# A change to a kernel

A Trainium2 kernel in raw Bass. Each change is traced through the code before it is run; then its result is given, and at the end why.

## The inputs

From the reference program:

~~~python
D_MODEL = 1024
BATCH = 1
SEQ = 1024
DEPTH = 1
N_META = 16
EPS = 1e-6
MLA_HEADS = 8
MLA_NOPE = 64
MLA_ROPE = 32
MLA_V = 64
Q_LORA = 384
KV_LORA = 256
ROPE_BASE = 10000.0
Q_BLOCK = 128
MLA_WIDTH = MLA_HEADS * MLA_V
HG_HEADS = 4
HG_DK = 128
HG_DV = 128
HG_CHUNK = 64
HG_FWIDTH = HG_HEADS * HG_DK
HG_WIDTH = HG_HEADS * HG_DV
N_GROUPS = 8
EXPERTS_PER_GROUP = 8
N_EXPERTS = N_GROUPS * EXPERTS_PER_GROUP
TOP_K = 2
D_EXPERT = 256
MOE_BLOCK = 128
IN_SIZES = (Q_LORA, KV_LORA, MLA_ROPE, HG_FWIDTH, HG_FWIDTH, HG_WIDTH, HG_WIDTH, D_MODEL, D_MODEL)
D_IN = sum(IN_SIZES)
kernel_name = 'hybrid_mla_hgrn2_hiermoe_block'
_drawn_inputs = setup_inputs
def setup_inputs(seed: int = 0) -> dict:
    key = jax.random.key(seed)
    ks = jax.random.split(key, 24)
    f32 = jnp.float32
    def nrm(k, shape, scale):
        return jax.random.normal(k, shape, f32) * scale
    def gain(k, shape):
        return 1.0 + 0.02 * jax.random.normal(k, shape, f32)
    return {
        'x': nrm(ks[0], (BATCH, SEQ, D_MODEL), 1.0),
        'meta_tokens': nrm(ks[1], (N_META, D_MODEL), 1.0),
        'attn_norm': gain(ks[2], (DEPTH, D_MODEL)),
        'w_in': nrm(ks[3], (DEPTH, D_MODEL, D_IN), D_MODEL ** -0.5),
        'q_norm': gain(ks[4], (DEPTH, Q_LORA)),
        'w_uq': nrm(ks[5], (DEPTH, Q_LORA, MLA_HEADS * (MLA_NOPE + MLA_ROPE)), Q_LORA ** -0.5),
        'kv_norm': gain(ks[6], (DEPTH, KV_LORA)),
        'w_ukv': nrm(ks[7], (DEPTH, KV_LORA, MLA_HEADS * (MLA_NOPE + MLA_V)), KV_LORA ** -0.5),
        'lb_table': nrm(ks[8], (DEPTH + 1, HG_FWIDTH), 0.5),
        'hg_norm': gain(ks[9], (DEPTH, HG_WIDTH)),
        'w_br_mla': nrm(ks[10], (DEPTH, MLA_WIDTH, D_MODEL), MLA_WIDTH ** -0.5),
        'w_br_hgrn': nrm(ks[11], (DEPTH, HG_WIDTH, D_MODEL), HG_WIDTH ** -0.5),
        'b_gate': nrm(ks[12], (DEPTH, 2, D_MODEL), 0.02),
        'w_out': nrm(ks[13], (DEPTH, D_MODEL, D_MODEL), D_MODEL ** -0.5),
        'ffn_norm': gain(ks[14], (DEPTH, D_MODEL)),
        'w_group': nrm(ks[15], (DEPTH, D_MODEL, N_GROUPS), D_MODEL ** -0.5),
        'b_group': nrm(ks[16], (DEPTH, N_GROUPS), 0.01),
        'w_route': nrm(ks[17], (DEPTH, D_MODEL, N_EXPERTS), D_MODEL ** -0.5),
        'b_route': nrm(ks[18], (DEPTH, N_EXPERTS), 0.01),
        'w1': nrm(ks[19], (DEPTH, N_EXPERTS, D_MODEL, D_EXPERT), D_MODEL ** -0.5),
        'w3': nrm(ks[20], (DEPTH, N_EXPERTS, D_MODEL, D_EXPERT), D_MODEL ** -0.5),
        'w2': nrm(ks[21], (DEPTH, N_EXPERTS, D_EXPERT, D_MODEL), D_EXPERT ** -0.5),
        'final_norm': gain(ks[22], (D_MODEL,)),
    }
def setup_inputs(seed=0):
    import zlib
    import numpy as np
    out = dict(_drawn_inputs(seed))
    spreads = {}
    factors = {'attn_norm': 3.287,
     'q_norm': 8.0,
     'kv_norm': 8.0,
     'hg_norm': 15.547,
     'b_gate': 6.649,
     'b_group': 36.88,
     'b_route': 39.944,
     'final_norm': 7.975,
     'ffn_norm': 8.0,
     'w_group': 2.729,
     'w_route': 2.915,
     'w1': 2.715}
    for name, (base, spread) in spreads.items():
        noise = np.random.default_rng([zlib.crc32(name.encode()), seed]).standard_normal(out[name].shape)
        drawn = base * np.exp(spread * noise) if base else spread * noise
        out[name] = __import__('jax').numpy.asarray(drawn.astype(out[name].dtype))
    for name, factor in factors.items():
        out[name] = (out[name] * factor).astype(out[name].dtype)
    return out
~~~

## The kernel

This version passes the check below. Parts that the changes do not touch are left out, as marked.

~~~python
from contextlib import ExitStack
import numpy as np
import concourse.bass as bass
from concourse import mybir
F32 = mybir.dt.float32
F32R = mybir.dt.float32r
I32 = mybir.dt.int32
U32 = mybir.dt.uint32
ACT = mybir.ActivationFunctionType
ALU = mybir.AluOpType
AX = mybir.AxisListType
P = 128
D = 1024
DK = D // P
SEQ = 1024
TT = SEQ // P
# ... lines 17 to 32 left out
GROUPS, PER_GROUP, EXPERTS, DE = 8, 8, 64, 256
ROWS = 4
SLOTS = 1024
CAP = 64
NBUF = 7
XB = 3
PAIRS = EXPERTS // 2
AHEAD = 3
LEAST = -3.0e38
SKIP = 4096.0
THIRDS = [(0, 352), (352, 352), (704, NT - 704)]
SWAP = [(i + ROPE // 2) % ROPE for i in range(ROPE)]
class Steps:
    def __init__(self, eng, sem):
        self.eng, self.sem, self.base, self.k = eng, sem, 0, 0
    def mark(self, ins):
        ins.then_inc(self.sem, 1)
        self.k += 1
    def link(self, ins):
        self.mark(ins)
        self.eng.wait_ge(self.sem, self.base + self.k)
    def now(self):
        return self.base + self.k
    def enter(self, i, per):
        self.outer, self.per = self.base + self.k, per
        self.base, self.k = self.outer + i * per, 0
    def leave(self, n):
        assert self.k == self.per, (self.k, self.per)
        self.base, self.k = self.outer + n * self.per, 0
class Ctx:
    def __init__(self, a, out):
        self.x, self.meta_tokens, self.attn_norm, self.w_in = a["x"], a["meta_tokens"], a["attn_norm"], a["w_in"]
        self.q_norm, self.w_uq, self.kv_norm, self.w_ukv = a["q_norm"], a["w_uq"], a["kv_norm"], a["w_ukv"]
        self.lb_table, self.hg_norm, self.b_gate = a["lb_table"], a["hg_norm"], a["b_gate"]
        self.w_br_mla, self.w_br_hgrn, self.w_out = a["w_br_mla"], a["w_br_hgrn"], a["w_out"]
        self.ffn_norm, self.w_group, self.b_group = a["ffn_norm"], a["w_group"], a["b_group"]
        self.w_route, self.b_route, self.final_norm = a["w_route"], a["b_route"], a["final_norm"]
# ... lines 70 to 72 left out
def semaphores(nc, phase):
    made = []
    def clear():
        nc.clear_and_free_semaphores(made)
        nc.all_engine_barrier()
    phase.callback(clear)
    def sem(name):
        made.append(nc.alloc_semaphore(name=name))
        return made[-1]
    return sem
# ... lines 83 to 87 left out
def mm3(pe, out, lh, ll, rh, rl, start, stop):
    pe.matmul(out, lh, rh, start=start, stop=False)
    pe.matmul(out, lh, rl, start=False, stop=False)
    return pe.matmul(out, ll, rh, start=False, stop=stop)
def phase_project(nc, g):
    NCH = SEQ // CH
    NB = 2 * DK
    with ExitStack() as ph:
        sb = lambda n, s, d=F32: ph.enter_context(nc.sbuf_tensor(n, s, d))
        sem = semaphores(nc, ph)
        w = [sb(f"h_w{b}", [P, DK, P]) for b in range(2)]
        wh = [sb(f"h_wh{b}", [P, DK, P], F32R) for b in range(2)]
        wl = [sb(f"h_wl{b}", [P, DK, P], F32R) for b in range(2)]
# ... lines 101 to 121 left out
        right = lambda n, sh: g.qkv.enter_context(nc.sbuf_tensor(n, sh, F32, side="right"))
# ... lines 123 to 127 left out
        square, gain = d1[:, 0:SEQ], gt[0][:, :]
# ... lines 129 to 132 left out
        x_in = [sem(f"h_x_in{b}") for b in range(4)]
        gain_in, meta_in, cst_in, bias_in = sem("h_gain_in"), sem("h_meta_in"), sem("h_cst_in"), sem("h_bias_in")
        sum_ok, root_ok, u_ok, u_tr, uh_ok, ul_ok = (sem("h_sum_ok"), sem("h_root_ok"), sem("h_u_ok"), sem("h_u_tr"),
                                                     sem("h_uh_ok"), sem("h_ul_ok"))
        consts, cst, lb_ok, dv = sem("h_consts"), sem("h_cst"), sem("h_lb_ok"), sem("h_dv")
        w_in = [sem(f"h_w_in{b}") for b in range(2)]
        wh_ok, wl_ok, mm = sem("h_wh_ok"), sem("h_wl_ok"), sem("h_mm")
        sig_f, f_ok, lf_ok, b_ok, vt_ok, sig_q, q_ok, sig_g, g_ok = (
            sem("h_sig_f"), sem("h_f_ok"), sem("h_lf_ok"), sem("h_b_ok"), sem("h_vt_ok"), sem("h_sig_q"), sem("h_q_ok"),
            sem("h_sig_g"), sem("h_g_ok"))
        e_ok, m_ok, vtr, v_ok, ktr, kdn_ok, s0_mm, s0_ok = (
            sem("h_e_ok"), sem("h_m_ok"), sem("h_vtr"), sem("h_v_ok"), sem("h_ktr"), sem("h_kdn_ok"), sem("h_s0_mm"),
            sem("h_s0_ok"))
# ... lines 146 to 156 left out
        block = ph.enter_context(nc.Block())
        w_src = g.w_in[0].rearrange("(p j) n -> p j n", j=DK)
# ... lines 159 to 162 left out
        bank = lambda i, a=0, n=512, rows=P: g.ps[0:rows, i * 512 + a:i * 512 + a + n]
# ... lines 164 to 177 left out
        ORDER = [0, TT, 1, 2, 3, 4, 5, 6, 7]
        place = lambda t: (META, 0) if t == TT else (P, META + t * P)
# ... lines 180 to 200 left out
            def load_x(n):
                rows, col = place(ORDER[n])
                if rows == META:
                    sp.dma_start(x[xbuf(n)][0:META, :], g.meta_tokens).then_inc(x_in[xbuf(n)], 16)
                else:
                    sp.dma_start(x[xbuf(n)], g.x[0, col - META:col - META + P, :]).then_inc(x_in[xbuf(n)], 16)
            def load_w(J):
                kind, r = JOBS[J]
                flat = w[J % 2][:, :, :].rearrange("p j n -> p (j n)")
                if kind == "p":
                    sp.dma_start(w[J % 2][:, :, 0:ROPE], w_src[:, :, C_KPE:C_KPE + ROPE]).then_inc(w_in[J % 2], 16)
                elif kind in COL:
                    sp.dma_start(w[J % 2][:, :, :], w_src[:, :, COL[kind] + r * P:COL[kind] + (r + 1) * P]).then_inc(w_in[J % 2], 16)
                elif kind in "VK":
                    part = kv_src[:, :, :, NOPE:P] if kind == "V" else kv_src[:, :, :, 0:NOPE]
                    for j in range(2):
                        sp.dma_start(flat[:, j * 512:(j + 1) * 512].rearrange("p (h c) -> p h c", h=HEADS),
                                     part[:, j, :, :]).then_inc(w_in[J % 2], 16)
                else:
                    part = q_src[:, :, :, NOPE:QH] if kind == "R" else q_src[:, :, 4 * r:4 * r + 4, 0:NOPE]
                    size = HEADS * ROPE
                    for j in range(3):
                        sp.dma_start(flat[:, j * size:(j + 1) * size].rearrange("p (h c) -> p h c", h=part.shape[2]),
                                     part[:, j, :, :]).then_inc(w_in[J % 2], 16)
# ... lines 225 to 452 left out
        def _(dve):
# ... lines 454 to 470 left out
            def low(J):
                dve.wait_ge(wh_ok, J + 1)
                dve.tensor_tensor(used(wl, J), used(w, J), used(wh, J).bitcast(F32), ALU.subtract).then_inc(wl_ok, 1)
# ... lines 474 to 576 left out
            def rotated_q(n):
# ... lines 578 to 590 left out
                ins = dve.tensor_tensor(rope_q[r][:, cols], rope_q[r][:, cols], turned_q[:, cols], ALU.add)
# ... lines 592 to 866 left out
def phase_attention(nc, g):
    with ExitStack() as ph:
        sb = lambda n, s, d=F32: ph.enter_context(nc.sbuf_tensor(n, s, d))
        sem = semaphores(nc, ph)
# ... lines 871 to 873 left out
        rest_p, rest_T = sb("t_rest_p", [P, NT]), sb("t_rest_T", [P, TT + 1, P])
# ... lines 875 to 879 left out
        pa_ok, pb_ok, pc_ok = sem("t_pa_ok"), sem("t_pb_ok"), sem("t_pc_ok")
# ... lines 881 to 891 stand in the diff
        groups = lambda i: [list(range(a, min(a + 4, i + 1))) for a in range(0, i + 1, 4)]
        steps = [(n, i) for n in range(PAIRS) for i in range(TT)]
        g_before = [sum(len(groups(i)) for _, i in steps[:k]) for k in range(len(steps) + 1)]
# ... lines 895 to 898 left out
        turned = lambda k, n, m: g.ps[:, (T_BANK + k) * 512:(T_BANK + k) * 512 + n * P].rearrange(
# ... lines 900 to 906 left out
        br = [a[0].rearrange("(j p) n -> p j n", p=P) for a in (g.w_br_mla, g.w_br_hgrn)]
        @block.sync
        def _(sp):
            def load_w(f):
                src = br[1][:, :, FILL[f] * P:(FILL[f] + 1) * P] if f < DK else br[0][:, :, (f - DK) * P:(f - DK + 1) * P]
                sp.dma_start(g.br_w[f % 2][:, :, :], src).then_inc(w_in[f % 2], 16)
# ... lines 913 to 918 left out
            for h in range(HEADS):
# ... lines 920 to 925 stand in the diff
                if f < DK - 2:
                    sp.wait_ge(f_ok, 2 * f + 2)
                    sp.dma_start(g.gates[D + FILL[f] * P:D + (FILL[f] + 1) * P, :], g.br_gate[f % 2][:, 1, :]).then_inc(stored[f % 2], 16)
# ... lines 929 to 931 left out
            for b in range(2):
# ... lines 933 to 938 stand in the diff
            def expo(k, b):
# ... lines 940 to 949 left out
            def high(k):
                n, i = steps[k]
                c, m = out_cols(i)
                act.wait_ge(o_mm, k // 2 + 1)
                act.activation(g.omTh[:, n, c:c + m], g.ps[:, O_BANK * 512:O_BANK * 512 + m], ACT.Copy).then_inc(oh_ok, 1)
# ... lines 955 to 963 left out
            for k, (n, i) in enumerate(steps):
                if k and i % 2 == 0 and k != BREAK + 1:
                    high(k - 1)
                for gi in range(len(groups(i))):
                    copy(k, 0, gi, pa_ok)
# ... lines 969 to 974 stand in the diff
                    act.wait_ge(p_tr[REST], 1)
                    act.activation(rest_T[:, 0:4, :], turned(0, 4, P), ACT.Copy).then_inc(pr_ok, 1)
# ... lines 977 to 1011 left out
            def low(k):
                n, i = steps[k]
                c0, m = out_cols(i)
                dve.wait_ge(oh_ok, k // 2 + 1)
                dve.tensor_tensor(g.omTl[:, n, c0:c0 + m], g.ps[:, O_BANK * 512:O_BANK * 512 + m],
                                  g.omTh[:, n, c0:c0 + m].bitcast(F32), ALU.subtract).then_inc(ol_ok, 1)
# ... lines 1018 to 1178 left out
def expert_loaders(g):
    up = [a[0].rearrange("e (p j) f -> p e j f", j=DK) for a in (g.w1, g.w3)]
    down = g.w2[0].rearrange("e (j p) n -> p e j n", j=2)
    def load_up(eng, e, b):
        for r in range(2):
            eng.dma_start(g.r13[b][:, r, :, :], up[r][:, bass.ds(e, 1), :, :].rearrange("p a j f -> p (a j) f")
                          ).then_inc(g.w_up_in[b], 16)
    def load_down(eng, e, b):
# ... lines 1187 to 1303 stand in the diff
                                   sb("f_not8", [P, 8]), sb("f_sel", [P, 8, 8]))
        ex8, sc, warm = sb("f_ex8", [P, 8]), sb("f_sc", [P, 16]), sb("f_warm", [P, 1])
        V = [sb(f"f_V{b}", [P, 2, 3, EXPERTS]) for b in range(2)]
        Ms = [sb(f"f_Ms{b}", [P, EXPERTS]) for b in range(2)]
        Pm = sb("f_Pm", [P, 2, P])
# ... lines 1309 to 1320 stand in the diff
            sem("f_rt_ok"), sem("f_u_ok"))
        h_tr, hT_ok, lg_mm, lg_ok, eg_ok, d_ok, ed_ok, M_ok, ga_ok, Vt_ok, Vg_ok = (
            sem("f_h_tr"), sem("f_hT_ok"), sem("f_lg_mm"), sem("f_lg_ok"), sem("f_eg_ok"), sem("f_d_ok"), sem("f_ed_ok"),
            sem("f_M_ok"), sem("f_ga_ok"), sem("f_Vt_ok"), sem("f_Vg_ok"))
        rk_mm, P_ok, oh_mm, cum_ok, slot_ok, rows_ok, warm_ok, dv, rec_out = (
            sem("f_rk_mm"), sem("f_P_ok"), sem("f_oh_mm"), sem("f_cum_ok"), sem("f_slot_ok"), sem("f_rows_ok"),
# ... lines 1327 to 1340 stand in the diff
                sp.wait_ge(h_ok, 2 * t + 2)
                sp.dma_start(g.h[t * P:(t + 1) * P, :], x[t % 2][:, :]).then_inc(h_out[t % 2], 16)
# ... lines 1343 to 1366 stand in the diff
                    sp.wait_ge(h_tr, 2 * t + 2)
# ... lines 1368 to 1391 stand in the diff
                      allow_small_or_imprecise_dtypes=True).then_inc(cst, 1)
            pool.iota(tok[:, :], pattern=[[P, TT]], base=-int(SKIP), channel_multiplier=1,
                      allow_small_or_imprecise_dtypes=True).then_inc(cst, 1)
# ... lines 1395 to 1398 left out
            pool.wait_ge(rec_z, 1)
            pool.iota(g.rec[:, :, :, 0], pattern=[[2 * P, TT], [1, 2]], base=0, channel_multiplier=2,
                      allow_small_or_imprecise_dtypes=True).then_inc(rec_z, 1)
# ... lines 1402 to 1410 stand in the diff
                settle(pool, g)
                for c in range(2):
                    pool.indirect_dma_start(out=g.table, out_offset=bass.IndirectOffsetOnAxis(ap=g.slot[:, t, c:c + 1], axis=0),
# ... lines 1414 to 1419 stand in the diff
            settle(pool, g)
            for i in range(XB - 1):
                pool.indirect_dma_start(out=xr[i], out_offset=None, in_=g.u2,
                                        in_offset=bass.IndirectOffsetOnAxis(ap=g.src[:, i:i + 1], axis=0),
                                        bounds_check=SEQ - 1, oob_is_err=False).then_inc(xr_in[i], 16)
# ... lines 1425 to 1434 stand in the diff
                               accum_out=st[:, q:q + 1]).then_inc(ss_ok, 1)
            def root(t):
                act.wait_ge(ss_ok, 2 * t + 2)
                act.wait_ge(s0_ok, t + 1)
                act.activation(st[:, 3:4], st[:, 1:2], ACT.Sqrt, scale=1.0 / D, bias=st[:, 2:3]).then_inc(rt_ok, 1)
            def turned(t, q):
# ... lines 1441 to 1444 left out
            def table(t, func, n):
                if 2 * t + n:
                    act.wait_ge(warm_ok, 2 * t + n)
                act.activation(warm[:, :], g.eps[:, :], func).then_inc(warm_ok, 1)
# ... lines 1449 to 1453 left out
            def valued(t):
                one = V[t % 2]
# ... lines 1456 to 1458 left out
                for k in range(2):
                    act.activation(one[:, k, 0, :], one[:, k, 2, :], ACT.Copy, scale=tok[:, t:t + 1]).then_inc(Vt_ok, 1)
                act.wait_ge(ga_ok, t + 1)
                for k in range(2):
# ... lines 1463 to 1468 stand in the diff
                    turned(t, 0)
                square(t, 1)
                root(t)
                if t < TT - 1:
                    turned(t, 0)
# ... lines 1474 to 1489 stand in the diff
                dve.wait_ge(w_mm, 2 * t + q + 1)
                cols = slice(q * 512, (q + 1) * 512)
                dve.tensor_tensor(x[t % 2][:, cols], x[t % 2][:, cols], bank(2 * (t % 2) + q), ALU.add).then_inc(h_ok, 1)
            def first_sum(t):
                dve.wait_ge(ss_ok, 2 * t + 1)
                if t:
                    dve.wait_ge(rt_ok, t)
                dve.tensor_scalar(st[:, 2:3], st[:, 0:1], 1.0 / D, EPS, ALU.mult, ALU.add).then_inc(s0_ok, 1)
# ... lines 1498 to 1539 left out
            def place(t):
                M = V[t % 2]
                dve.wait_ge(rk_mm, t + 1)
                for k in range(2):
                    ins = dve.scalar_tensor_tensor(out=tmp[:, :], in0=M[:, k, 2, :], scalar=1.0, in1=RK, op0=ALU.mult,
                                                   op1=ALU.mult, accum_out=rank[:, k:k + 1])
                    c.link(ins)
                if t:
                    dve.wait_ge(oh_mm, t)
                for k in range(2):
                    dve.tensor_scalar(Pm[:, k, :], io128[:, :, :].rearrange("p a s -> p (a s)"), rank[:, k:k + 1], None,
                                      ALU.is_equal).then_inc(P_ok, 1)
                dve.tensor_tensor(Mcum[:, :], Mcum[:, :], Ms[t % 2][:, :], ALU.add).then_inc(cum_ok, 1)
# ... lines 1553 to 1568 stand in the diff
                scaled(t)
# ... lines 1570 to 1589 left out
        def tensor(pe):
# ... lines 1591 to 1596 stand in the diff
                for j in range(4 * (n % 2), 4 * (n % 2) + 4):
                    last = mm3(pe, bank(2 * b + q), mh[b][:, j, :], ml[b][:, j, :], g.woh[:, j, q * 512:(q + 1) * 512],
# ... lines 1599 to 1601 left out
            def turn(t, q):
# ... lines 1603 to 1605 left out
                for j in range(4):
                    last = pe.transpose(bank(4 + q, j * P, P), x[t % 2][:, (4 * q + j) * P:(4 * q + j + 1) * P], g.ident[:, :])
# ... lines 1608 to 1659 left out
def experts_part(nc, g, sem):
    HALF = DE // 2
    LATE = (SLOTS // CAP - 1) * EXPERTS
    with ExitStack() as here:
        sb = lambda n, s, d=F32: here.enter_context(nc.sbuf_tensor(n, s, d))
# ... lines 1665 to 1671 stand in the diff
        y_out = [sem(f"m_y_out{b}") for b in range(XB)]
        x_tr, xT_ok, up_mm, sig_ok, prod_ok, hid_ok = (sem("m_x_tr"), sem("m_xT_ok"), sem("m_up_mm"), sem("m_sig_ok"),
                                                       sem("m_prod_ok"), sem("m_hid_ok"))
        h_tr, hT_ok, dn_mm, y_ok = sem("m_h_tr"), sem("m_hT_ok"), sem("m_dn_mm"), sem("m_y_ok")
# ... lines 1676 to 1688 left out
        gain, square = g.r2[1][:, 0, :], g.r2[1][:, 1, :]
        pair = [wide(3 + t // 2)[:, t % 2 * 2 * D:t % 2 * 2 * D + 2 * D].rearrange("p (c d) -> p c d", c=2) for t in range(TT)]
        h_in, gain_in, stored = sem("z_h_in"), sem("z_gain_in"), sem("z_stored")
        pair_in = [sem(f"z_pair_in{t}") for t in range(TT)]
        first_ok, sum_ok, ss_ok, rt_ok, rc_ok, o_ok = (sem("z_first_ok"), sem("z_sum_ok"), sem("z_ss_ok"), sem("z_rt_ok"),
                                                       sem("z_rc_ok"), sem("z_o_ok"))
        y_src = g.y.rearrange("(t c) d -> t c d", c=2)
        bank = lambda i, a=0, n=512, r0=0, r1=P: g.ps[r0:r1, i * 512 + a:i * 512 + a + n]
        late_bank = lambda i, a=0, n=512, rows=P: g.ps[0:rows, i * 512 + a:i * 512 + a + n]
        turned = lambda i, n: late_bank(i, 0, n * CAP).rearrange("p (j t) -> p j t", j=n)
# ... lines 1699 to 1785 left out
        def scalar(act):
# ... lines 1787 to 1794 left out
            for e in range(EXPERTS + 1):
# ... lines 1796 to 1800 left out
                if e >= 1:
# ... lines 1802 to 1807 stand in the diff
                                       bank(Y_BANK + (e + 1) % 2, 0, 512, CAP * q, CAP * (q + 1)), ACT.Copy,
                                       scale=g.gate[CAP * q:CAP * (q + 1), e - 1:e]).then_inc(y_ok, 1)
            def late(k, e, c):
# ... lines 1811 to 1922 left out
def phase_experts(nc, g):
# ... lines 1924 to 1933 stand in the diff
        def _(pool):
            first[1](pool)
# ... lines 1936 to 1941 stand in the diff
        def _(dve):
            first[3](dve)
# ... lines 1944 to 1955 stand in the diff
    g.table = nc.dram_tensor("slots", [EXPERTS * SLOTS, ROWS], F32, kind="Internal").ap()
    with ExitStack() as keep:
        g.most = keep.enter_context(nc.sbuf_tensor("most", [P, 1], I32))
        g.ident = keep.enter_context(nc.sbuf_tensor("ident", [P, P], F32))
# ... lines 1960 to 1965 left out
        g.ps = keep.enter_context(nc.psum_tensor("ps", [P, 8 * 512], F32))
        left = lambda st, n, sh, d=F32: st.enter_context(nc.sbuf_tensor(n, sh, d))
# ... lines 1968 to 1970 left out
        g.uTh = g.uT.enter_context(nc.sbuf_tensor("uTh", [P, DK, NT], F32R, side="right"))
        g.uTl = g.uT.enter_context(nc.sbuf_tensor("uTl", [P, DK, NT], F32R, side="right"))
        with ExitStack() as g.qkv:
# ... lines 1974 to 1977 left out
            g.br_w = [left(ring, f"br_w{b}", [P, 4, P]) for b in range(2)]
            g.br_wh = [left(ring, f"br_wh{b}", [P, 4, P], F32R) for b in range(2)]
# ... lines 1980 to 2022 stand in the diff
# ... lines 2023 to 2042 left out
~~~

## The check

Each version is built for the chip and then run in the instruction-level simulator with its race detector on. The run must end, and the outputs must be finite and agree with the reference within bounds. A version can fail by a data race, a semaphore race, a deadlock, NaN or inf, wrong values, a read of memory that it has not written, or a refusal by the build. The simulator fills memory that was never written with NaN and refuses most reads of bytes that still belong to an earlier tile. The race detector takes semaphore waits and drains, with what follows from them, as order. Queue order serves between TensorE's matmuls and transposes, except in the row-tile case below; on another engine it does not order a compute instruction's write after an earlier compute instruction's read, whatever the distance. It also counts as data races, when nothing orders them, two engines on one PSUM bank and 32-partition quadrant, reads included; two matmuls from different row tiles of one tiling mode into one bank and quadrant; and two Pool instructions in which different Q7 cores both read or both write the same 16 partitions, the cores being counted from each operand's start partition. A wait on an engine's compute instruction covers its earlier compute instructions. Most reads of SBUF or PSUM bytes last written under another tensor's name are refused, padding included.

## Change 1, to the kernel above

~~~diff
--- before.py
+++ after.py
@@ -881,11 +881,13 @@
         pr_ok, o_mm, oh_ok, ol_ok, dv = sem("t_pr_ok"), sem("t_o_mm"), sem("t_oh_ok"), sem("t_ol_ok"), sem("t_dv")
         ro_mm, rh_ok, rl_ok = sem("t_ro_mm"), sem("t_rh_ok"), sem("t_rl_ok")
         w_in, gate_in, stored = ([sem(f"t_{n}{b}") for b in range(2)] for n in ("w_in", "gate_in", "stored"))
+        table_ok, table_out = sem("t_table_ok"), sem("t_table_out")
         m_gate_in, wh_ok, wl_ok, f_mm, f_ok = sem("t_m_gate_in"), sem("t_wh_ok"), sem("t_wl_ok"), sem("t_f_mm"), sem("t_f_ok")
         block = ph.enter_context(nc.Block())
         PAIRS, REST = HEADS // 2, 2
         S_BANK, T_BANK, O_BANK, R_BANK, RO_BANK, F_BANK = (0, 2), 4, 6, 0, 3, 7
         BREAK = TT - 1
+        TABLE_PARTS = EXPERTS * SLOTS * ROWS // P // SLOTS
         FILL = list(range(2, DK)) + [0, 1]
         rows = lambda i: P - META if i == 0 else P
         qcol = lambda i: 0 if i == 0 else P * i - META
@@ -920,6 +922,10 @@
                 sp.dma_start(mask_r[h * META:(h + 1) * META, :], g.mask[0:META, 0:META]).then_inc(mask_in, 16)
             for n in range(2):
                 sp.dma_start(g.br_gate[n][:, 0, :], g.gates[n * P:(n + 1) * P, :]).then_inc(m_gate_in, 16)
+            sp.wait_ge(table_ok, 1)
+            for n in range(TABLE_PARTS):
+                sp.dma_start(g.table.rearrange("(p s) r -> p (s r)", p=P)[:, n * SLOTS:(n + 1) * SLOTS],
+                             rest_p[:, 0:SLOTS]).then_inc(table_out, 16)
             for f in range(DK):
                 sp.wait_ge(wl_ok, f + 1)
                 load_w(f + 2)
@@ -933,6 +939,7 @@
                 sp.wait_ge(w_in[b], 16 * (DK // 2 + 1))
         @block.gpsimd
         def _(pool):
+            pool.memset(rest_p[:, 0:SLOTS], SKIP).then_inc(table_ok, 1)
             pool.memset(rest_q[:, :, :], 0.0).then_inc(zeroed, 1)
         @block.scalar
         def _(act):
@@ -969,6 +976,7 @@
                 copy(k, 1, 0, pb_ok)
                 if k == BREAK:
                     act.wait_ge(mx_ok[REST], 1)
+                    act.wait_ge(table_out, 16 * TABLE_PARTS)
                     act.activation(rest_p[:, :], rest_score(0, NT), ACT.Exp, bias=negmax[:, REST:REST + 1],
                                    accum_out=total[:, REST:REST + 1]).then_inc(exp_ok[REST], 1)
                     high(k)
@@ -1187,117 +1195,105 @@
         eng.dma_start(g.r2[b][:, :, :], down[:, bass.ds(e, 1), :, :].rearrange("p a j n -> p (a j) n")
                       ).then_inc(g.w_down_in[b], 16)
     return load_up, load_down
-def phase_merge(nc, g):
-    with ExitStack() as ph:
-        sb = lambda n, s, d=F32: ph.enter_context(nc.sbuf_tensor(n, s, d))
-        sem = semaphores(nc, ph)
-        w, wh, wl = g.br_w, g.br_wh, g.br_wl
-        gate = g.br_gate + [sb(f"e_gate{b}", [P, 2, SEQ]) for b in range(2, 4)]
-        m = [sb(f"e_m{b}", [P, SEQ]) for b in range(2)]
-        wo = [sb(f"e_wo{b}", [P, 2, D]) for b in range(2)]
-        wo_in = [sem(f"e_wo_in{b}") for b in range(2)]
-        woh_ok, wol_ok = sem("e_woh_ok"), sem("e_wol_ok")
-        w_in = [sem(f"e_w_in{b}") for b in range(2)]
-        gate_in = [sem(f"e_gate_in{b}") for b in range(4)]
-        stored = [sem(f"e_stored{b}") for b in range(2)]
-        wh_ok, wl_ok, mm_ok, m_ok, dv = sem("e_wh_ok"), sem("e_wl_ok"), sem("e_mm_ok"), sem("e_m_ok"), sem("e_dv")
-        block = ph.enter_context(nc.Block())
-        bank = lambda i: g.ps[:, i * 512:(i + 1) * 512]
-        w_src = g.w_br_mla[0].rearrange("(j p) n -> p j n", p=P)
-        wo_src = g.w_out[0].rearrange("(j p) n -> p j n", p=P)
-        @block.sync
-        def _(sp):
-            def load_w(n):
-                if n >= 3:
-                    sp.wait_ge(wl_ok, n - 2)
-                sp.dma_start(w[n % 2][:, :, :], w_src[:, :, n * P:(n + 1) * P]).then_inc(w_in[n % 2], 16)
-            def load_gates(n):
-                if n >= 4:
-                    sp.wait_ge(m_ok, n - 3)
-                for r in range(2):
-                    sp.dma_start(gate[n % 4][:, r, :], g.gates[n * P + r * D:(n + 1) * P + r * D, :]).then_inc(gate_in[n % 4], 16)
-            def store(n):
-                sp.wait_ge(m_ok, n + 1)
-                sp.dma_start(g.merged[n * P:(n + 1) * P, :], m[n % 2][:, :]).then_inc(stored[n % 2], 16)
-            def load_out(n):
-                if n >= 2:
-                    sp.wait_ge(wol_ok, n - 1)
-                sp.dma_start(wo[n % 2][:, :, :], wo_src[:, 2 * n:2 * n + 2, :]).then_inc(wo_in[n % 2], 16)
-            load_w(2)
-            load_gates(2)
-            load_out(0)
-            load_w(3)
-            load_gates(3)
-            load_out(1)
-            for n in range(DK):
-                store(n)
-                if n + 4 < DK:
-                    load_w(n + 4)
-                    load_gates(n + 4)
-                if n in (1, 2):
-                    load_out(n + 1)
-            for b in range(2):
-                sp.wait_ge(stored[b], 16 * (DK // 2))
-        @block.scalar
-        def _(act):
-            def high(n):
-                if n >= 2:
-                    act.wait_ge(mm_ok, 2 * (n - 1))
-                    act.wait_ge(w_in[n % 2], 16 * ((n - 2) // 2) + 16)
-                act.activation(wh[n % 2][:, :, :], w[n % 2][:, :, :], ACT.Copy).then_inc(wh_ok, 1)
-            def high_out(n):
-                act.wait_ge(wo_in[n % 2], 16 * (n // 2) + 16)
-                act.activation(g.woh[:, 2 * n:2 * n + 2, :], wo[n % 2][:, :, :], ACT.Copy).then_inc(woh_ok, 1)
-            high(1)
-            for n in range(2, DK):
-                high(n)
-                if n < 6:
-                    high_out(n - 2)
-        @block.vector
-        def _(dve):
-            c = Steps(dve, dv)
-            def low(n):
-                dve.wait_ge(wh_ok, n)
-                dve.tensor_tensor(wl[n % 2][:, :, :], w[n % 2][:, :, :], wh[n % 2][:, :, :].bitcast(F32),
-                                  ALU.subtract).then_inc(wl_ok, 1)
-            low(1)
-            for n in range(DK):
-                if n >= 2:
-                    dve.wait_ge(gate_in[n % 4], 32 * ((n - 2) // 4) + 32)
-                    dve.wait_ge(stored[n % 2], 16 * (n // 2))
-                for q in range(2):
-                    dve.wait_ge(mm_ok, 2 * n + q + 1)
-                    cols = slice(q * 512, (q + 1) * 512)
-                    c.mark(dve.tensor_tensor(m[n % 2][:, cols], gate[n % 4][:, 0, cols], bank(2 * (n % 4) + q), ALU.mult))
-                if n + 2 < DK:
-                    low(n + 2)
-                dve.wait_ge(dv, c.now())
-                dve.tensor_tensor(m[n % 2][:, :], m[n % 2][:, :], gate[n % 4][:, 1, :], ALU.add).then_inc(m_ok, 1)
-                if n < 4:
-                    dve.wait_ge(woh_ok, n + 1)
-                    dve.tensor_tensor(g.wol[:, 2 * n:2 * n + 2, :], wo[n % 2][:, :, :],
-                                      g.woh[:, 2 * n:2 * n + 2, :].bitcast(F32), ALU.subtract).then_inc(wol_ok, 1)
-        @block.tensor
-        def _(pe):
-            for n in range(DK):
-                if n:
-                    pe.wait_ge(wl_ok, n)
-                if n >= 4:
-                    pe.wait_ge(m_ok, n - 3)
-                for q in range(2):
-                    cols = slice(q * 512, (q + 1) * 512)
-                    for j in range(4):
-                        last = mm3(pe, bank(2 * (n % 4) + q), wh[n % 2][:, j, :], wl[n % 2][:, j, :],
-                                   g.omTh[:, j, cols], g.omTl[:, j, cols], j == 0, j == 3)
-                    last.then_inc(mm_ok, 1)
+def merge_part(nc, g, sem):
+    w, wh, wl, wo, M = g.br_w, g.br_wh, g.br_wl, g.wo_raw, g.M
+    wo_in = [sem(f"e_wo_in{b}") for b in range(2)]
+    woh_ok, wol_ok = sem("e_woh_ok"), sem("e_wol_ok")
+    w_in = [sem(f"e_w_in{b}") for b in range(2)]
+    gate_in = [sem(f"e_gate_in{n}") for n in range(DK)]
+    wh_ok, wl_ok, mm_ok, g_ok, m_ok = sem("e_wh_ok"), sem("e_wl_ok"), sem("e_mm_ok"), sem("e_g_ok"), sem("e_m_ok")
+    g.m_ok, g.wol_ok, g.mm_ok = m_ok, wol_ok, mm_ok
+    bank = lambda i: g.ps[:, i * 512:(i + 1) * 512]
+    w_src = g.w_br_mla[0].rearrange("(j p) n -> p j n", p=P)
+    wo_src = g.w_out[0].rearrange("(j p) n -> p j n", p=P)
+    other = [g.br_gate[n][:, 1, :] for n in range(2)]
+    gate = [g.br_gate[0][:, 0, :], g.br_gate[1][:, 0, :], g.h_tile[0][:, :], g.h_tile[1][:, :],
+            g.br_gate[0][:, 0, :], g.br_gate[1][:, 0, :], other[0], other[1]]
+    ORDER = [(n, q) for n in range(DK - 2) for q in range(2)] + [(n, q) for q in range(2) for n in (DK - 2, DK - 1)]
+    done = lambda n, q: ORDER.index((n, q)) + 1
+    def sync(sp):
+        def load_w(n):
+            if n >= 3:
+                sp.wait_ge(wl_ok, n - 2)
+            sp.dma_start(w[n % 2][:, :, :], w_src[:, :, n * P:(n + 1) * P]).then_inc(w_in[n % 2], 16)
+        def load_gates(n):
+            if n >= 4:
+                sp.wait_ge(m_ok, done(n - 4, 1) if n < 6 else done(n - 6, 1))
+            sp.dma_start(gate[n], g.gates[n * P:(n + 1) * P, :]).then_inc(gate_in[n], 16)
+            for q in range(2):
+                sp.dma_start(M[q][:, n, :], g.gates[D + n * P:D + (n + 1) * P, q * 512:(q + 1) * 512]).then_inc(gate_in[n], 16)
+        def load_out(n):
+            if n >= 2:
+                sp.wait_ge(wol_ok, n - 1)
+            sp.dma_start(wo[n % 2][:, :, :], wo_src[:, 2 * n:2 * n + 2, :]).then_inc(wo_in[n % 2], 16)
+        load_w(2)
+        load_out(0)
+        load_gates(2)
+        load_w(3)
+        load_gates(3)
+        load_out(1)
+        load_gates(4)
+        load_w(4)
+        load_gates(6)
+        load_out(2)
+        load_gates(5)
+        load_w(5)
+        load_gates(7)
+        load_out(3)
+        load_w(6)
+        load_w(7)
+    def scalar(act):
+        def high(n):
+            if n >= 2:
+                act.wait_ge(mm_ok, done(n - 2, 1))
+                act.wait_ge(w_in[n % 2], 16 * ((n - 2) // 2) + 16)
+            act.activation(wh[n % 2][:, :, :], w[n % 2][:, :, :], ACT.Copy).then_inc(wh_ok, 1)
+        def high_out(n):
+            act.wait_ge(wo_in[n % 2], 16 * (n // 2) + 16)
+            act.activation(g.woh[:, 2 * n:2 * n + 2, :], wo[n % 2][:, :, :], ACT.Copy).then_inc(woh_ok, 1)
+        high(1)
+        for n in range(2, DK):
+            high(n)
+            if n < 6:
+                high_out(n - 2)
+    def tensor(pe):
+        for n, q in ORDER:
+            if n:
+                pe.wait_ge(wl_ok, n)
+            if n >= 4:
+                pe.wait_ge(m_ok, done(n - 4, q))
+            cols = slice(q * 512, (q + 1) * 512)
+            for j in range(4):
+                last = mm3(pe, bank(2 * (n % 4) + q), wh[n % 2][:, j, :], wl[n % 2][:, j, :], g.omTh[:, j, cols],
+                           g.omTl[:, j, cols], j == 0, j == 3)
+            last.then_inc(mm_ok, 1)
+    def merge_piece(dve, n, q):
+        cols = slice(q * 512, (q + 1) * 512)
+        one = gate[n][:, cols]
+        if n >= 2:
+            dve.wait_ge(gate_in[n], 48)
+        dve.wait_ge(mm_ok, done(n, q))
+        dve.tensor_tensor(one, one, bank(2 * (n % 4) + q), ALU.mult).then_inc(g_ok, 1)
+        dve.wait_ge(g_ok, done(n, q))
+        dve.tensor_tensor(M[q][:, n, :], one, other[n][:, cols] if n < 2 else M[q][:, n, :], ALU.add).then_inc(m_ok, 1)
+    def merge_split(dve, n):
+        for m in ((1, 2) if n == 0 else (n + 2,)):
+            dve.wait_ge(wh_ok, m)
+            dve.tensor_tensor(wl[m % 2][:, :, :], w[m % 2][:, :, :], wh[m % 2][:, :, :].bitcast(F32), ALU.subtract).then_inc(wl_ok, 1)
+        if n < 4:
+            dve.wait_ge(woh_ok, n + 1)
+            dve.tensor_tensor(g.wol[:, 2 * n:2 * n + 2, :], wo[n % 2][:, :, :], g.woh[:, 2 * n:2 * n + 2, :].bitcast(F32),
+                              ALU.subtract).then_inc(wol_ok, 1)
+    g.merge_piece, g.merge_split = merge_piece, merge_split
+    return sync, scalar, tensor
 def output_part(nc, g, sem):
     with ExitStack() as here:
-        m, mh, ml, x = g.m, g.mh, g.ml, g.h_tile
+        mh, ml, x = g.mh, g.ml, g.h_tile
+        merged = lambda t: g.M[t // 4][:, :, t % 4 * P:t % 4 * P + P]
         sb = lambda n, s, d=F32: here.enter_context(nc.sbuf_tensor(n, s, d))
         gain, hT = g.norm_gain, g.hT
         u, junk = sb("f_u", [P, D]), sb("f_junk", [P, 512])
         R = GROUPS + EXPERTS
-        FILLS = EXPERTS * SLOTS * ROWS // P // SLOTS
         wr, br, gT = sb("f_wr", [P, DK, R]), sb("f_br", [P, R]), sb("f_gT", [P, DK])
         st = sb("f_stat", [P, 4])
         lg, top, idx, not8, sel = (sb("f_lg", [P, R]), sb("f_top", [P, 2, 8]), sb("f_idx", [P, 2, 8], U32),
@@ -1309,12 +1305,10 @@
         Mcum, tmp, rank = sb("f_Mcum", [P, EXPERTS]), sb("f_tmp", [P, EXPERTS]), sb("f_rank", [P, 2])
         io8, io128, tok, upper = sb("f_io8", [P, 8]), sb("f_io128", [P, 2, EXPERTS]), sb("f_tok", [P, TT]), sb("f_upper", [P, P])
         srcf = sb("f_srcf", [P, PAIRS])
-        fill, xr, xr_in = g.fill, g.xrow, g.x_in
-        cst_in, cst, z_ok, rec_z, fill_ok, filled = (sem("f_cst_in"), sem("f_cst"), sem("f_z_ok"), sem("f_rec_z"),
-                                                     sem("f_fill_ok"), sem("f_filled"))
-        m_in = [sem(f"f_m_in{b}") for b in range(2)]
+        xr, xr_in = g.xrow, g.x_in
+        cst_in, cst, z_ok, rec_z = sem("f_cst_in"), sem("f_cst"), sem("f_z_ok"), sem("f_rec_z")
         x_in = [sem(f"f_x_in{b}") for b in range(2)]
-        h_out = [sem(f"f_h_out{b}") for b in range(2)]
+        h_out = g.h_out = [sem(f"f_h_out{b}") for b in range(2)]
         u_out = sem("f_u_out")
         mh_ok, ml_ok, wr_ok, w_mm, h_ok, ss_ok, s0_ok, rt_ok, u_ok = (
             sem("f_mh_ok"), sem("f_ml_ok"), sem("f_wr_ok"), sem("f_w_mm"), sem("f_h_ok"), sem("f_ss_ok"), sem("f_s0_ok"),
@@ -1327,14 +1321,9 @@
             sem("f_warm_ok"), sem("f_dv"), sem("f_rec_out"))
         g.rec_out, g.most_ok = rec_out, sem("f_most_ok")
         bank = lambda i, a=0, n=512: g.ps[:, i * 512 + a:i * 512 + a + n]
-        m_src = g.merged.rearrange("(j p) t -> p j t", p=P)
         LG = lambda t: bank(6 if t < TT - 1 else 0, 0, R)
         RK, LISTS = bank(6, P, EXPERTS), lambda a, n: bank(7, a, n)
         def sync(sp):
-            def load_m(t):
-                if t >= 2:
-                    sp.wait_ge(ml_ok, t - 1)
-                sp.dma_start(m[t % 2][:, :, :], m_src[:, :, t * P:(t + 1) * P]).then_inc(m_in[t % 2], 16)
             def load_x(t):
                 sp.dma_start(x[t % 2][:, :], g.x[0, t * P:(t + 1) * P, :]).then_inc(x_in[t % 2], 16)
             def store_h(t):
@@ -1343,24 +1332,15 @@
             def store_u(t):
                 sp.wait_ge(u_ok, t + 1)
                 sp.dma_start(g.u2[t * P:(t + 1) * P, :], u[:, :]).then_inc(u_out, 16)
-            for t in range(2):
-                load_m(t)
-                load_x(t)
-            with nc.allow_non_contiguous_dma(reason="a small gain turned once"):
-                sp.dma_start(gT[:, :], g.ffn_norm[0].rearrange("(j p) -> p j", p=P)).then_inc(cst_in, 16)
-            sp.dma_start(wr[:, :, 0:GROUPS], g.w_group[0].rearrange("(j p) n -> p j n", p=P)).then_inc(cst_in, 16)
-            sp.dma_start(wr[:, :, GROUPS:R], g.w_route[0].rearrange("(j p) n -> p j n", p=P)).then_inc(cst_in, 16)
-            sp.dma_start(br[:, 0:GROUPS], g.b_group[0:1, :].to_broadcast([P, GROUPS])).then_inc(cst_in, 16)
-            sp.dma_start(br[:, GROUPS:R], g.b_route[0:1, :].to_broadcast([P, EXPERTS])).then_inc(cst_in, 16)
-            sp.dma_start(gain[:, :], g.ffn_norm[0:1, :].to_broadcast([P, D])).then_inc(cst_in, 16)
-            sp.wait_ge(fill_ok, 1)
-            for n in range(FILLS):
-                sp.dma_start(g.table.rearrange("(p s) r -> p (s r)", p=P)[:, n * SLOTS:(n + 1) * SLOTS],
-                             fill[:, :]).then_inc(filled, 16)
-            load_m(2)
+            sp.wait_ge(g.m_ok, 8)
+            load_x(0)
+            load_x(1)
+            sp.wait_ge(g.mm_ok, 2 * DK)
+            sp.wait_ge(g.m_ok, 2 * DK)
+            g.load_up(sp, 0, 0)
+            g.load_down(sp, 0, 0)
+            g.load_up(sp, 1, 1)
             for t in range(TT - 1):
-                if t + 3 < TT:
-                    load_m(t + 3)
                 store_h(t)
                 store_u(t)
                 if t + 2 < TT:
@@ -1368,24 +1348,24 @@
                     sp.wait_ge(h_out[t % 2], 16 * (t // 2 + 1))
                     load_x(t + 2)
                 if t == 0:
-                    for b in range(AHEAD):
-                        g.load_up(sp, b, b)
-                        g.load_down(sp, b, b)
+                    g.load_down(sp, 1, 1)
+                    g.load_down(sp, 2, 2)
+                elif t == 1:
+                    sp.wait_ge(ml_ok, 4)
+                    g.load_up(sp, 2, 2)
+                elif t == 5:
+                    sp.wait_ge(ml_ok, TT)
+                    g.load_up(sp, 3, 3)
             sp.wait_ge(w_mm, 2 * TT)
-            g.load_up(sp, AHEAD, AHEAD)
+            g.load_down(sp, 3, 3)
             store_u(TT - 1)
-            g.load_down(sp, AHEAD, AHEAD)
+            g.load_up(sp, 4, 4)
             store_h(TT - 1)
-            for b in range(AHEAD + 1, NBUF):
+            g.load_down(sp, 4, 4)
+            for b in range(5, NBUF):
                 g.load_up(sp, b, b)
-                if b == NBUF - 1:
-                    sp.wait_ge(u_out, 16 * TT)
-                    sp.wait_ge(h_tr, 2 * TT)
-                    for c in range(2):
-                        sp.wait_ge(h_out[c], 16 * (TT // 2))
                 g.load_down(sp, b, b)
         def gpsimd(pool):
-            pool.memset(fill[:, :], SKIP).then_inc(fill_ok, 1)
             pool.iota(io8[:, :], pattern=[[1, 8]], base=0, channel_multiplier=0,
                       allow_small_or_imprecise_dtypes=True).then_inc(cst, 1)
             pool.iota(io128[:, :, :], pattern=[[0, 2], [1, EXPERTS]], base=0, channel_multiplier=0,
@@ -1402,9 +1382,8 @@
             pool.iota(g.rec[:, :, :, 2], pattern=[[P, TT], [0, 2]], base=0, channel_multiplier=1,
                       allow_small_or_imprecise_dtypes=True).then_inc(rec_z, 1)
             pool.wait_ge(rec_z, 3)
-            pool.wait_ge(filled, 16 * FILLS)
-            for i in range(XB - 1):
-                pool.memset(xr[i], 0.0).then_inc(z_ok, 1)
+            pool.wait_ge(g.m_ok, 2 * DK)
+            pool.memset(xr[0], 0.0).then_inc(z_ok, 1)
             def record(t):
                 pool.wait_ge(slot_ok, t + 1)
                 pool.wait_ge(ga_ok, t + 1)
@@ -1414,6 +1393,8 @@
                                             in_=g.rec[:, t, c, :], in_offset=None).then_inc(rec_out, 16)
             for t in range(TT - 1):
                 record(t)
+            pool.wait_ge(u_ok, TT)
+            pool.memset(xr[1], 0.0).then_inc(z_ok, 1)
             pool.wait_ge(z_ok, XB - 1)
             pool.wait_ge(rows_ok, 2)
             pool.wait_ge(u_out, 16 * TT)
@@ -1425,10 +1406,12 @@
             record(TT - 1)
         def scalar(act):
             def split(t):
-                act.wait_ge(m_in[t % 2], 16 * (t // 2) + 16)
+                if t == 0:
+                    act.wait_ge(g.wol_ok, DK // 2)
+                act.wait_ge(g.m_ok, 14 if t < 4 else 16)
                 if t >= 2:
                     act.wait_ge(w_mm, 2 * (t - 2) + 2)
-                act.activation(mh[t % 2][:, :, :], m[t % 2][:, :, :], ACT.Copy).then_inc(mh_ok, 1)
+                act.activation(mh[t % 2][:, :, :], merged(t), ACT.Copy).then_inc(mh_ok, 1)
             def square(t, q):
                 act.wait_ge(h_ok, 2 * t + q + 1)
                 act.activation(junk[:, :], x[t % 2][:, q * 512:(q + 1) * 512], ACT.Square,
@@ -1463,6 +1446,7 @@
                     act.activation(one[:, k, 1, :], one[:, k, 2, :], ACT.Copy, scale=g.rec[:, t, k, 1:2]).then_inc(Vg_ok, 1)
             split(0)
             split(1)
+            table(0, ACT.Sqrt, 0)
             for t in range(TT):
                 square(t, 0)
                 if t == TT - 1:
@@ -1474,16 +1458,15 @@
                 turned(t, 1)
                 if t + 2 < TT:
                     split(t + 2)
-                table(t, ACT.Exp, 0)
+                table(t, ACT.Exp, 1)
                 shares(t)
                 valued(t)
-                table(t, ACT.Sqrt, 1)
+                table(t, ACT.Sqrt, 2)
         def vector(dve):
             c = Steps(dve, dv)
             def low(t):
                 dve.wait_ge(mh_ok, t + 1)
-                dve.tensor_tensor(ml[t % 2][:, :, :], m[t % 2][:, :, :], mh[t % 2][:, :, :].bitcast(F32),
-                                  ALU.subtract).then_inc(ml_ok, 1)
+                dve.tensor_tensor(ml[t % 2][:, :, :], merged(t), mh[t % 2][:, :, :].bitcast(F32), ALU.subtract).then_inc(ml_ok, 1)
             def add(t, q):
                 if q == 0:
                     dve.wait_ge(x_in[t % 2], 16 * (t // 2) + 16)
@@ -1553,16 +1536,27 @@
             def slots(t):
                 dve.scalar_tensor_tensor(out=g.slot[:, t, :], in0=sc[:, 4:6], scalar=float(SLOTS), in1=rank[:, :], op0=ALU.mult,
                                          op1=ALU.add).then_inc(slot_ok, 1)
-            low(0)
-            low(1)
             dve.wait_ge(cst_in, 96)
             dve.wait_ge(cst, 5)
             for j in range(DK):
                 dve.tensor_scalar(wr[:, j, :], wr[:, j, :], gT[:, j:j + 1], None, ALU.mult).then_inc(wr_ok, 1)
+            for n in range(DK - 2):
+                g.merge_piece(dve, n, 0)
+                g.merge_piece(dve, n, 1)
+                g.merge_split(dve, n)
+            g.merge_piece(dve, DK - 2, 0)
+            g.merge_piece(dve, DK - 1, 0)
+            low(0)
+            g.merge_piece(dve, DK - 2, 1)
+            g.merge_piece(dve, DK - 1, 1)
+            low(1)
             for t in range(TT):
                 add(t, 0)
-                first_sum(t)
+                if t < TT - 1:
+                    first_sum(t)
                 add(t, 1)
+                if t == TT - 1:
+                    first_sum(t)
                 if t:
                     place(t - 1)
                     slots(t - 1)
@@ -1591,6 +1585,8 @@
             def quarter(t, n):
                 b, q = t % 2, n // 2
                 if n == 0:
+                    if t == 0:
+                        pe.wait_ge(g.wol_ok, DK // 2)
                     pe.wait_ge(ml_ok, t + 1)
                 if n % 2 == 0 and t >= 2:
                     pe.wait_ge(h_ok, 2 * (t - 2) + q + 1)
@@ -1665,7 +1661,7 @@
         x, x_in = g.xrow, g.x_in
         xT = [sb(f"m_xT{b}", [P, DK, P]) for b in range(2)]
         sig = [sb(f"m_sig{b}", [P, HALF]) for b in range(2)]
-        y = [g.y_first] + [sb(f"m_y{b}", [P, D]) for b in range(1, XB)]
+        y = g.y_first + [sb(f"m_y{b}", [P, D]) for b in range(2, XB)]
         prod, hid = sb("m_prod", [P, HALF]), sb("m_hid", [P, HALF])
         hT = sb("m_hT", [P, 2, CAP])
         x_zero = sem("m_x_zero")
@@ -1802,6 +1798,8 @@
                     i, k = (e - 1) // 2, (e - 1) % 2
                     if k == 0 and i >= XB:
                         act.wait_ge(y_out[i % XB], 16 * (i // XB))
+                    elif k == 0 and i < 2:
+                        act.wait_ge(g.h_out[i], 16 * (TT // 2))
                     act.wait_ge(dn_mm, e)
                     for q in range(2):
                         act.activation(y[i % XB][CAP * k:CAP * (k + 1), q * 512:(q + 1) * 512],
@@ -1924,10 +1922,11 @@
     with ExitStack() as ph:
         sem = semaphores(nc, ph)
         g.x_in = [sem(f"x_rows_in{b}") for b in range(XB)]
-        first, then = output_part(nc, g, sem), experts_part(nc, g, sem)
+        merge, first, then = merge_part(nc, g, sem), output_part(nc, g, sem), experts_part(nc, g, sem)
         block = ph.enter_context(nc.Block())
         @block.sync
         def _(sp):
+            merge[0](sp)
             first[0](sp)
             then[0](sp)
         @block.gpsimd
@@ -1936,6 +1935,7 @@
             then[1](pool)
         @block.scalar
         def _(act):
+            merge[1](act)
             first[2](act)
             then[2](act)
         @block.vector
@@ -1944,12 +1944,12 @@
             then[3](dve)
         @block.tensor
         def _(pe):
+            merge[2](pe)
             first[4](pe)
             then[4](pe)
 def program(nc, a, out):
     g = Ctx(a, out)
     g.gates = nc.dram_tensor("gates", [2 * D, SEQ], F32, kind="Internal").ap()
-    g.merged = nc.dram_tensor("merged", [D, SEQ], F32, kind="Internal").ap()
     g.h = nc.dram_tensor("h_mid", [SEQ, D], F32, kind="Internal").ap()
     g.u2 = nc.dram_tensor("u_moe", [SEQ, D], F32, kind="Internal").ap()
     g.y = nc.dram_tensor("y_moe", [2 * SEQ, D], F32, kind="Internal").ap()
@@ -1980,43 +1980,47 @@
             g.br_wl = [left(ring, f"br_wl{b}", [P, 4, P], F32R) for b in range(2)]
             g.br_gate = [left(ring, f"br_gate{b}", [P, 2, SEQ]) for b in range(2)]
             phase_attention(nc, g)
-        wo = ExitStack()
-        g.woh = wo.enter_context(nc.sbuf_tensor("woh", [P, DK, D], F32R, side="right"))
-        g.wol = wo.enter_context(nc.sbuf_tensor("wol", [P, DK, D], F32R, side="right"))
-        phase_merge(nc, g)
         ring.close()
         om.close()
         oh.close()
-        wraw, late = ExitStack(), ExitStack()
-        g.r13 = [left(wraw, f"r13_{b}", [P, 2, DK, DE]) for b in range(AHEAD)]
-        g.r2 = [left(wraw, f"r2_{b}", [P, 2, D]) for b in range(AHEAD)]
-        wo.close()
+        late = ExitStack()
         right = lambda n, sh, d=F32: late.enter_context(nc.sbuf_tensor(n, sh, d, side="right"))
-        for b in range(AHEAD, AHEAD + 2):
-            g.r13.append(right(f"r13_{b}", [P, 2, DK, DE]))
-            g.r2.append(right(f"r2_{b}", [P, 2, D]))
-        last = right(f"r13_{NBUF - 1}", [P, 2, DK, DE])
+        place = lambda n, sh, d=F32: left(late, n, sh, d)
+        up, down = (lambda b: place(f"r13_{b}", [P, 2, DK, DE])), (lambda b: place(f"r2_{b}", [P, 2, D]))
+        with ExitStack() as early:
+            g.M = [left(early, f"e_M{q}", [P, DK, 512]) for q in range(2)]
+        r13 = {b: up(b) for b in (2, 3)}
+        r13[0], r13[1] = up(0), up(1)
+        r2 = {b: down(b) for b in (0, 1, 2)}
+        rows_0 = place("rows0", [P, D])
+        with ExitStack() as early:
+            g.wo_raw = [left(early, f"e_wo{b}", [P, 2, D]) for b in range(2)]
+        with ExitStack() as early:
+            g.mh, g.ml = [], []
+            for b in range(2):
+                g.mh.append(left(early, f"f_mh{b}", [P, DK, P], F32R))
+                g.ml.append(left(early, f"f_ml{b}", [P, DK, P], F32R))
+        r2[3], r2[6] = down(3), down(6)
+        with ExitStack() as early:
+            g.h_tile = [left(early, f"f_x{b}", [P, D]) for b in range(2)]
+            g.norm_gain, g.hT = left(early, "f_gain", [P, D]), left(early, "f_hT", [P, DK, P])
+        g.y_first = [place(f"m_y{b}", [P, D]) for b in range(2)]
+        g.xrow = [t[:, :] for t in [rows_0] + [place(f"rows{b}", [P, D]) for b in range(1, XB)]]
         g.src, g.dst, g.gate = right("src", [P, PAIRS], I32), right("dst", [P, PAIRS], I32), right("gate", [P, EXPERTS])
         g.rec, g.slot = right("rec", [P, TT, 2, ROWS]), right("slot", [P, TT, 2], I32)
         with ExitStack() as early:
-            g.fill = early.enter_context(nc.sbuf_tensor("fill", [P, SLOTS], F32, side="right"))
-        g.xrow = [right(f"rows{b}", [P, D])[:, :] for b in range(XB - 1)]
-        with ExitStack() as early:
-            g.m = [left(early, f"f_m{b}", [P, DK, P]) for b in range(2)]
-            g.mh = [left(early, f"f_mh{b}", [P, DK, P], F32R) for b in range(2)]
-            g.ml = [left(early, f"f_ml{b}", [P, DK, P], F32R) for b in range(2)]
-            g.h_tile = [left(early, f"f_x{b}", [P, D]) for b in range(2)]
-            g.norm_gain, g.hT = left(early, "f_gain", [P, D]), left(early, "f_hT", [P, DK, P])
-        g.r13 += [left(wraw, f"r13_{NBUF - 2}", [P, 2, DK, DE]), last]
-        g.r2 += [left(wraw, f"r2_{b}", [P, 2, D]) for b in range(NBUF - 2, NBUF)]
-        g.xrow.append(left(wraw, f"rows{XB - 1}", [P, D])[:, :])
-        g.y_first = left(wraw, "m_y0", [P, D])
+            g.woh = early.enter_context(nc.sbuf_tensor("woh", [P, DK, D], F32R, side="right"))
+            g.wol = early.enter_context(nc.sbuf_tensor("wol", [P, DK, D], F32R, side="right"))
+        for b in (4, 5, 6):
+            r13[b] = right(f"r13_{b}", [P, 2, DK, DE])
+            if b < 6:
+                r2[b] = right(f"r2_{b}", [P, 2, D])
+        g.r13, g.r2 = [r13[b] for b in range(NBUF)], [r2[b] for b in range(NBUF)]
         g.w_up_in = [keep.enter_context(nc.semaphore(f"w_up_in{b}")) for b in range(NBUF)]
         g.w_down_in = [keep.enter_context(nc.semaphore(f"w_down_in{b}")) for b in range(NBUF)]
         g.load_up, g.load_down = expert_loaders(g)
         phase_experts(nc, g)
         late.close()
-        wraw.close()
 _INPUTS = ["x", "meta_tokens", "attn_norm", "w_in", "q_norm", "w_uq", "kv_norm", "w_ukv", "lb_table", "hg_norm",
            "w_br_mla", "w_br_hgrn", "b_gate", "w_out", "ffn_norm", "w_group", "b_group", "w_route", "b_route",
            "w1", "w3", "w2", "final_norm"]
~~~

### Trace

1. Hunks in order.
 - Attention semaphores `table_ok`, `table_out`; constant `TABLE_PARTS`.
 - Attention sync: writes `g.table` from `rest_p[:, 0:SLOTS]`.
 - Attention pool: memsets that slice. Attention act: waits on `table_out` before the Exp into `rest_p`.
 - `phase_merge` becomes `merge_part`: tensors `g.M`, `g.wo_raw`, gates held in `br_gate` and `h_tile`, semaphores `e_*`.
 - `output_part`: `merged(t)` replaces `m`; `fill`, `m_in` and `FILLS` go; `h_out` is shared.
 - Output sync: the opening loads are replaced, and expert loads are placed anew.
 - Output pool: no fill; the `xr` memsets move. Output act: `split` waits, one more `table` call.
 - Output vector: merge pieces go in front. PE: a `wol_ok` wait.
 - Experts: `y_first` is a list, with an `h_out` wait.
 - `phase_experts` chains merge, output and experts. `program` gets a new left/right layout.

2. Table fill. `TABLE_PARTS` = 64*1024*4/128/1024 = 2. Pool memsets 1024 of the 1040 columns and raises `table_ok` to 1. Sync waits for 1 and issues two DMAs, so `table_out` reaches 32. Does the Exp overwrite `rest_p` while a DMA reads it? `act.wait_ge(table_out, 16 * TABLE_PARTS)` asks for exactly 32, the full count of both, which is what the Trainium skill's DMA page requires of a completion wait. The fill is closed, and neither operand touches PSUM.

3. Merge start. For (0,0) and (0,1) PE has no wait and reads `wh[0]`, `wl[0]`, prepared in attention; `mm_ok` reaches 2. For n = 1 PE does `pe.wait_ge(wl_ok, 1)`. Act runs `high(1)`, giving `wh_ok` 1, then `high(2)` once `mm_ok` >= done(0,1) = 2 and `w_in[0]` >= 16, which `load_w(2)` supplies. Sync issues `load_w(2)`, `load_out(0)` and `load_gates(2)`, then `load_w(3)` needs `wl_ok` >= 1. That increment comes only from `merge_split(dve, 0)`.

4. Does Vector reach `merge_split(0)`? The stream of `vector` opens with
 `dve.wait_ge(cst_in, 96)`
 `dve.wait_ge(cst, 5)`
 then the eight `wr` scalings, and only then `g.merge_piece(dve, 0, 0)`. Who raises `cst_in`? The old sync had six DMAs with `.then_inc(cst_in, 16)`: `gT`, `wr[:, :, 0:GROUPS]`, `wr[:, :, GROUPS:R]`, two for `br`, and `gain`; 6*16 = 96. All six are minus lines in the hunk at 1343. Its plus lines are `sp.wait_ge(g.m_ok, 8)`, two `load_x`, two waits, `load_up(0)`, `load_down(0)` and `load_up(1)`.

5. Were the six moved? The hunk header promises 15 new lines: three context, eight added, four context, which matches what is printed, so none is hidden there. The `sync` of `merge_part` is wholly new and loads only `w`, gates, `M` and `wo`. The pool, act and tensor hunks add no DMA on `cst_in`. The name remains only in the `sem("f_cst_in")` tuple and in the wait. Could an unprinted unchanged line raise it? Old lines 1395 to 1398 sit among the pool iotas; the removed DMAs alone already made the 96, so the passing count is fully explained by them. `cst_in` therefore stays at 0.

6. Consequence, run by hand. Vector stops at `cst_in` before any merge piece, so `wl_ok`, `m_ok` and `wol_ok` stay 0. PE stops at `wl_ok` >= 1 after two groups. Sync stops in `load_w(3)`. Act completes `high(2)` and, with `wo_in[0]` at 16, `high_out(0)`. It then stops in `high(3)`, which asks `mm_ok` for done(1,1) = 4 while it stands at 2. Pool does its iotas and stops at `pool.wait_ge(g.m_ok, 2 * DK)`. Five engines wait with nothing in flight. Even without the wait, `wr`, `br`, `gT` and `gain` would have no writer.

7. Could a race or refusal appear before that? New left layout, in KiB from its base: `M` 0-32, then `r13_2`, `r13_3` over it; `r13_0`, `r13_1` 32-64; `r2_0..2` 64-88; `rows0` 88-92; `wo_raw` 92-108, shared with `mh`/`ml`; `h_tile` 108-116; gain and `hT` to 124. The ring is 28 KiB (`br_w`, `br_wh`, `br_wl` 12, `br_gate` 16). Where `om` and `oh` lie is in lines left out. If the hgrn pair takes 0-32 and the MLA pair 32-64, then `M` covers dead data and the ring fills 64-92. Before the stop `M` columns for n = 2, `h_tile[0]`, `w[0]`, `wo_raw[0]`, `woh` and `wh` are written, and these lie off each other. A conflict with `omTh` cannot be shown from the printed lines.

8. Later aliases, briefly. `load_x(0)` and `load_x(1)` wait for `m_ok` >= 8 = done(3,1), after the last use of `gate[3]`. `split(0)` waits for `wol_ok` 4 before overwriting `wo_raw`. `load_up(2)` waits for `ml_ok` 4, the last read of `M[0]`, and `load_up(3)` for 8. `r13_4` over `woh` comes after `w_mm` 16. The first two `y` writes wait for `h_out` 64. `rows1` over the gain waits for `u_ok` 8. These hold.

9. Space. Left 124 plus right 64 gives 188 KiB of large tensors, against 112 + 72 = 184 before, while the experts part drops one 4 KiB `y`. That part keeps its total. The output part grows by 4, but its small tensors come to about 16 KiB, under what the experts part held before (`xT` 8, `sig` 1, two `y` 8, `prod`, `hid`, `hT` 1.5). That makes about 204 KiB, about 1 KiB above the old 184 + 18.5 but still under the about 208 KiB usable, so a refusal for space is not likely.

10. Weighing. The missing six DMAs stop Vector on every schedule, at the head of the merged phase, before any of the later aliases matters. A placement clash of `M` with live `omTh` is only possible and rests on unseen lines. The forecast is a hang: Vector waiting for `cst_in` to reach 96, with every other engine waiting behind it.

Verdict before the run: it deadlocks (chance of passing: 3 in 100).

### Result

The version deadlocked.

~~~text
DeadlockException: Deadlock detected!
simulate(): machine quiescent with 41 timeline(s) still parked — deadlock:
  core 0 I-10638: parked on SemWait { wait: SyncWait { sync_type: semaphore, id: 134, ant_name: Some("e_wl_ok"), wait_mode: sem_ge_imm, wait_value: Some(1), wait_reg: None }, receive_overhead_ns: 29 }
  core 0 I-10656:
~~~

## Why change 1 failed

Another version passed the same check. Against the failing version:

~~~diff
--- before.py
+++ after.py
@@ -1332,6 +1332,13 @@
             def store_u(t):
                 sp.wait_ge(u_ok, t + 1)
                 sp.dma_start(g.u2[t * P:(t + 1) * P, :], u[:, :]).then_inc(u_out, 16)
+            with nc.allow_non_contiguous_dma(reason="a small gain turned once"):
+                sp.dma_start(gT[:, :], g.ffn_norm[0].rearrange("(j p) -> p j", p=P)).then_inc(cst_in, 16)
+            sp.dma_start(wr[:, :, 0:GROUPS], g.w_group[0].rearrange("(j p) n -> p j n", p=P)).then_inc(cst_in, 16)
+            sp.dma_start(wr[:, :, GROUPS:R], g.w_route[0].rearrange("(j p) n -> p j n", p=P)).then_inc(cst_in, 16)
+            sp.dma_start(br[:, 0:GROUPS], g.b_group[0:1, :].to_broadcast([P, GROUPS])).then_inc(cst_in, 16)
+            sp.dma_start(br[:, GROUPS:R], g.b_route[0:1, :].to_broadcast([P, EXPERTS])).then_inc(cst_in, 16)
+            sp.dma_start(gain[:, :], g.ffn_norm[0:1, :].to_broadcast([P, D])).then_inc(cst_in, 16)
             sp.wait_ge(g.m_ok, 8)
             load_x(0)
             load_x(1)
@@ -1414,6 +1421,8 @@
                 act.activation(mh[t % 2][:, :, :], merged(t), ACT.Copy).then_inc(mh_ok, 1)
             def square(t, q):
                 act.wait_ge(h_ok, 2 * t + q + 1)
+                if q:
+                    act.wait_ge(ss_ok, 2 * t + 1)
                 act.activation(junk[:, :], x[t % 2][:, q * 512:(q + 1) * 512], ACT.Square,
                                accum_out=st[:, q:q + 1]).then_inc(ss_ok, 1)
             def root(t):
@@ -1536,10 +1545,6 @@
             def slots(t):
                 dve.scalar_tensor_tensor(out=g.slot[:, t, :], in0=sc[:, 4:6], scalar=float(SLOTS), in1=rank[:, :], op0=ALU.mult,
                                          op1=ALU.add).then_inc(slot_ok, 1)
-            dve.wait_ge(cst_in, 96)
-            dve.wait_ge(cst, 5)
-            for j in range(DK):
-                dve.tensor_scalar(wr[:, j, :], wr[:, j, :], gT[:, j:j + 1], None, ALU.mult).then_inc(wr_ok, 1)
             for n in range(DK - 2):
                 g.merge_piece(dve, n, 0)
                 g.merge_piece(dve, n, 1)
@@ -1550,6 +1555,10 @@
             g.merge_piece(dve, DK - 2, 1)
             g.merge_piece(dve, DK - 1, 1)
             low(1)
+            dve.wait_ge(cst_in, 96)
+            dve.wait_ge(cst, 5)
+            for j in range(DK):
+                dve.tensor_scalar(wr[:, j, :], wr[:, j, :], gT[:, j:j + 1], None, ALU.mult).then_inc(wr_ok, 1)
             for t in range(TT):
                 add(t, 0)
                 if t < TT - 1:
~~~

`vector` in `output_part` opens with `dve.wait_ge(cst_in, 96)`, ahead of every `g.merge_piece` and `g.merge_split`. The change deleted all six DMAs that raised `cst_in` (6 * 16 = 96), so it stays 0. Vector therefore never issues the subtraction that raises `wl_ok`.

TensorE finishes two groups and waits for `wl_ok` >= 1 at n = 1. Sync waits for the same value in `load_w(3)`. ScalarE waits for `mm_ok` 4 while it stands at 2, and GpSimd waits for `m_ok` 16. The parked `e_wl_ok` wait with value 1 is likely one of the first two, since the message names no engine. It is the consequence, and Vector's wait is the root.

The repair restores the six DMAs and moves Vector's wait and the `wr` scaling behind `low(1)`. Both parts are needed against the deadlock. It also adds `act.wait_ge(ss_ok, 2 * t + 1)` before the second `square`, which has no part in the deadlock. The change had moved `first_sum` behind `add(t, 1)` for the last tile, so `h_ok` no longer implied there that the first square, which writes the same `junk`, had finished. The DMAs stand in `first[0]`, after `merge[0](sp)`, which stops in `load_w(3)` until Vector's first split. With the wait left in front, the cycle would remain (not run). This is a cure, since it also gives `wr`, `br`, `gT` and `gain` their writer.

The deciding rule comes from the code: a `wait_ge` needs increments whose issue does not depend on it. A chip would hang too. The Trainium skill's page on debugging hangs names unsatisfiable semaphore waits as a cause.

The trace in hindsight. The forecast was right, and by the real cause. Steps 4 to 6 decided it: six increments of 16 removed, none added, and Vector's wait ahead of all merge work. Recounted: 96, done(1,1) = 4, done(3,1) = 8, the 15 lines of the hunk, 124 + 64 = 188 KiB against 184. 

The trace did not notice that restoring the DMAs in their place would still leave a cycle through `load_w(3)`. Step 7 left open where the attention outputs lie, because those lines are left out. The pass of the other version, whose layout is the same, settles in the simulator the doubt on overlap in step 7, and its build settles the one on space in step 9. The trace named no second fault. It also passed over the move of `first_sum(TT - 1)` behind `add(TT - 1, 1)` and the order between the two squares into `junk` that this move took away. The passing version adds a wait there; whether the detector would have reported a race without it was not run.

To carry over. When phases are fused and a load block is removed or moved, count the remaining increments of each semaphore still waited on. Then check that the queue issuing them does not itself first need work that stands behind that wait.
